# A change to a kernel

A Trainium2 kernel in Tile. Each change is traced through the code before it is run; then its result is given, and at the end why.

## The inputs

From the reference program:

~~~python
D_MODEL = 1024
BATCH = 1
SEQ = 512
DEPTH = 2
N_EVEN = (DEPTH + 1) // 2
N_ODD = DEPTH // 2
A_CHUNK = 128
A_GROUPS = 4
A_WIDTH = D_MODEL // 2
A_GROUP_DIM = A_WIDTH // A_GROUPS
B_HEADS = 8
B_NOPE = 64
B_ROPE = 32
B_VDIM = 64
B_Q_RANK = 384
B_KV_RANK = 256
B_BLOCK = 128
B_WIDTH = B_HEADS * B_VDIM
ROPE_THETA = 10000.0
EVEN_IN = 2 * A_WIDTH + B_Q_RANK + B_KV_RANK + B_ROPE
C_HEADS = 4
C_DK = D_MODEL // 2 // C_HEADS
C_DV = D_MODEL // C_HEADS
C_GATE_RANK = 16
C_GATE_TAU = 16.0
C_CHUNK = 64
ODD_IN = 2 * C_HEADS * C_DK + 2 * C_HEADS * C_DV + C_GATE_RANK
D_FF = 4 * D_MODEL
ALPHA = (2.0 * DEPTH) ** 0.25
BETA = (8.0 * DEPTH) ** -0.25
LN_EPS = 1e-5
kernel_name = "hybrid_gmlp_mla_gla_deepnorm"
_drawn_inputs = setup_inputs
def setup_inputs(seed: int = 0) -> dict:
    key = jax.random.key(seed)
    ks = jax.random.split(key, 26)
    def nrm(k, shape, scale):
        return jax.random.normal(k, shape, jnp.float32) * scale
    def gain(k, shape):
        return 1.0 + nrm(k, shape, 0.02)
    d = D_MODEL
    return {
        "x": nrm(ks[0], (BATCH, SEQ, d), 1.0),
        "positions": jnp.broadcast_to(jnp.arange(SEQ, dtype=jnp.int32), (BATCH, SEQ)),
        "ln1_g": gain(ks[1], (DEPTH, d)),
        "ln1_b": nrm(ks[2], (DEPTH, d), 0.02),
        "ln2_g": gain(ks[3], (DEPTH, d)),
        "ln2_b": nrm(ks[4], (DEPTH, d), 0.02),
        "w_in_even": nrm(ks[5], (N_EVEN, d, EVEN_IN), d ** -0.5),
        "a_w_s": nrm(ks[6], (N_EVEN, A_GROUPS, A_CHUNK, A_CHUNK), A_CHUNK ** -0.5),
        "a_b_s": 1.0 + nrm(ks[7], (N_EVEN, A_GROUPS, A_CHUNK), 0.1),
        "a_ln_g": gain(ks[8], (N_EVEN, A_GROUPS, A_GROUP_DIM)),
        "a_ln_b": nrm(ks[9], (N_EVEN, A_GROUPS, A_GROUP_DIM), 0.02),
        "b_q_norm": gain(ks[10], (N_EVEN, B_Q_RANK)),
        "b_kv_norm": gain(ks[11], (N_EVEN, B_KV_RANK)),
        "b_w_uq": nrm(ks[12], (N_EVEN, B_Q_RANK, B_HEADS * (B_NOPE + B_ROPE)), B_Q_RANK ** -0.5),
        "b_w_ukv": nrm(ks[13], (N_EVEN, B_KV_RANK, B_HEADS * (B_NOPE + B_VDIM)), B_KV_RANK ** -0.5),
        "w_out_even": nrm(ks[14], (N_EVEN, A_WIDTH + B_WIDTH, d), BETA * (A_WIDTH + B_WIDTH) ** -0.5),
        "w_in_odd": nrm(ks[15], (N_ODD, d, ODD_IN), d ** -0.5),
        "c_w_gate": nrm(ks[16], (N_ODD, C_GATE_RANK, C_HEADS * C_DK), C_GATE_RANK ** -0.5),
        "c_b_gate": nrm(ks[17], (N_ODD, C_HEADS * C_DK), 0.1),
        "c_ln_g": gain(ks[18], (N_ODD, C_DV)),
        "c_ln_b": nrm(ks[19], (N_ODD, C_DV), 0.02),
        "w_out_odd": nrm(ks[20], (N_ODD, C_HEADS * C_DV, d), BETA * (C_HEADS * C_DV) ** -0.5),
        "w_ff1": nrm(ks[21], (DEPTH, d, D_FF), d ** -0.5),
        "w_ff2": nrm(ks[22], (DEPTH, D_FF, d), BETA * D_FF ** -0.5),
    }
def setup_inputs(seed=0):
    import zlib
    import numpy as np
    out = dict(_drawn_inputs(seed))
    spreads = {}
    factors = {'a_b_s': 3.214,
     'a_ln_g': 34.892,
     'a_ln_b': 31.459,
     'b_q_norm': 8.0,
     'b_kv_norm': 8.0,
     'c_b_gate': 6.236,
     'c_ln_g': 26.301,
     'c_ln_b': 25.96}
    for name, (base, spread) in spreads.items():
        noise = np.random.default_rng([zlib.crc32(name.encode()), seed]).standard_normal(out[name].shape)
        drawn = base * np.exp(spread * noise) if base else spread * noise
        out[name] = __import__('jax').numpy.asarray(drawn.astype(out[name].dtype))
    for name, factor in factors.items():
        out[name] = (out[name] * factor).astype(out[name].dtype)
    return out
~~~

## The kernel

This version passes the check below. Parts that the changes do not touch are left out, as marked.

~~~python
import itertools
import math
from collections import deque
from contextlib import ExitStack
import numpy as np
import concourse.bass as bass
import concourse.tile as tile
from concourse import mybir
from concourse._compat import with_exitstack
F32 = mybir.dt.float32
F32R = mybir.dt.float32r
I32 = mybir.dt.int32
# ... lines 13 to 15 left out
P = 128
D = 1024
S = 512
NT = S // P
KD = D // P
DFF = 4 * D
# ... lines 22 to 38 left out
WG = 1024
def two_pi_parts():
    rest, parts = 2.0 * math.pi, []
    for _ in range(3):
# ... lines 43 to 45 left out
        parts.append(c)
        rest -= c
    return parts + [float(np.float32(rest))]
class Fill:
# ... lines 50 to 53 left out
    def add(self, gen, w):
        self.q.append(gen)
        self.left += w
        return gen
    def _step(self):
        try:
            c = next(self.q[0])
# ... lines 61 to 79 left out
def trunk(ctx: ExitStack, tc: tile.TileContext, a: dict, out: bass.AP):
    nc = tc.nc
    ctx.enter_context(tc.manual_schedule(engines={mybir.EngineType.PE}))
    const = ctx.enter_context(tc.tile_pool(name="const", bufs=1))
    wp = ctx.enter_context(tc.tile_pool(name="wp", bufs=8))
    sm = ctx.enter_context(tc.tile_pool(name="sm", bufs=6))
    ps = ctx.enter_context(tc.tile_pool(name="ps", bufs=1, space=bass.MemoryType.PSUM))
    XH = const.tile([P, KD, S], F32R, name="XH")
    XL = const.tile([P, KD, S], F32R, name="XL")
# ... lines 89 to 95 left out
    cycle = itertools.cycle(["mm", "sc", "mm", "sc", "mm", "o"])
    def bank(name, tag=None):
        tag = tag or next(cycle)
        return ps.tile([P, 512], F32, tag=tag, name=name, bufs=BANKS[tag])
    def granule(src, kb, cols, pool=wp, raw=None):
        n = kb * cols
        if raw is None:
            raw = wp.tile([P, WG], F32, tag="raw", name="raw", bufs=3)
        hi = pool.tile([P, WG], F32R, tag="whi", name="whi")
        lo = pool.tile([P, WG], F32R, tag="wlo", name="wlo")
        nc.sync.dma_start(raw[:, :n].rearrange("p (k c) -> p k c", k=kb), src.rearrange("(k p) c -> p k c", p=P))
        nc.scalar.copy(hi[:, :n], raw[:, :n])
        nc.vector.tensor_tensor(lo[:, :n], raw[:, :n], hi[:, :n].bitcast(F32), ALU.subtract)
        v = lambda x: x[:, :n].rearrange("p (k c) -> p k c", k=kb)
        return v(hi), v(lo)
    def weave(a, b, n):
        live = True
        while live:
            live = False
            for g, m in ((b, 1), (a, n)):
                for _ in range(m):
                    c = next(g, None)
                    if c is None:
                        break
                    live = True
                    yield c
    def granules(w, r0, rows, kb, cols, pool=wp):
        return [granule(w[r:r + kb * P, cols], kb, cols.stop - cols.start, pool) for r in range(r0, r0 + rows, kb * P)]
    def mm3(acc, lh, ll, rh, rl, first, last):
        nc.tensor.matmul(acc, lh, rh, start=first, stop=False)
        nc.tensor.matmul(acc, lh, rl, start=False, stop=False)
        nc.tensor.matmul(acc, ll, rh, start=False, stop=last)
    def split(hi, lo, src):
        nc.scalar.copy(hi, src)
        nc.vector.tensor_tensor(lo, src, hi.bitcast(F32), ALU.subtract)
    def rsqrt_(var, n, eps=LN_EPS):
# ... lines 132 to 135 left out
        nc.vector.tensor_scalar(v, var, eps, None, ALU.add)
        nc.vector.tensor_scalar(w, var, eps, -0.5, ALU.add, ALU.mult)
        nc.vector.tensor_scalar(y.bitcast(I32), v.bitcast(I32), -0.5, MAGIC_RSQRT, ALU.mult, ALU.add)
        for _ in range(3):
# ... lines 140 to 144 left out
            nc.vector.scalar_tensor_tensor(y, t, 1.5, y, ALU.add, ALU.mult)
        return y
    def tb(t):
        return slice(t * P, (t + 1) * P)
    def to_xT(src, k0, nk, t):
        for k in range(0, nk, 4):
            m = min(4, nk - k)
            pt = bank("xt", "tp")
            for j in range(m):
                nc.tensor.transpose(pt[:, j * P:(j + 1) * P], src[:, (k + j) * P:(k + j + 1) * P], ident)
            split(XH[:, k0 + k:k0 + k + m, tb(t)], XL[:, k0 + k:k0 + k + m, tb(t)],
                  pt[:, :m * P].rearrange("p (k c) -> p k c", k=m))
# ... lines 157 to 159 left out
    def new_stats():
        return [sm.tile([P, 2, 6], F32, tag="st", name="st", bufs=8) for _ in range(NT)]
    def add_cols(t, cols, acc, first, stats=()):
        x = XN[:, t, cols]
        nc.vector.scalar_tensor_tensor(x, x, ALPHA if first else 1.0, acc, ALU.mult, ALU.add)
        n = (cols.stop - cols.start) // max(1, len(stats))
        for i, st in enumerate(stats):
            nc.vector.bn_stats(st, x[:, i * n:(i + 1) * n])
    def add_half(t, n, acc, first, stats):
        add_cols(t, slice(n * 512, (n + 1) * 512), acc, first, [stats[t][:, n]] if stats else ())
    def ln_block(t, stats):
# ... lines 171 to 173 left out
        nc.vector.scalar_tensor_tensor(x, x, mv[:, 0:1], LG, ALU.subtract, ALU.mult)
        rs = rsqrt_(mv[:, 1:2], 1)
        nc.vector.scalar_tensor_tensor(x, x, rs, LB, ALU.mult, ALU.add)
    def ln_store(t, stats):
# ... lines 178 to 183 left out
        nc.vector.tensor_scalar(w, mv[:, 1:2], LN_EPS, -0.5, ALU.add, ALU.mult)
        for c in (slice(0, 512), slice(512, D)):
            nc.vector.scalar_tensor_tensor(x[:, c], x[:, c], mv[:, 0:1], LG[:, c], ALU.subtract, ALU.mult)
        nc.vector.reciprocal(y, q)
        nc.vector.tensor_scalar(z, y, y, w, ALU.mult, ALU.mult)
        nc.vector.scalar_tensor_tensor(rs, z, 1.5, y, ALU.add, ALU.mult)
        for c in (slice(0, 512), slice(512, D)):
            nc.vector.scalar_tensor_tensor(x[:, c], x[:, c], rs, LB[:, c], ALU.mult, ALU.add)
            nc.sync.dma_start(out[tb(t), c], x[:, c])
    def norms(mm, stats, bt=None):
        for t in range(NT):
            mm(t, 0, 0, KD)
            yield
# ... lines 197 to 199 left out
            mm(t, 1, 6, KD)
            ln_block(t, stats[t])
            yield
    def block_T(t):
        to_xT(XN[:, t, :], 0, KD, t)
    def act_stat(acc, lh, ll, g, per, ks, last):
        for k in ks:
            wh, wl = g[k // per]
            mm3(acc, lh[k], ll[k], wh[:, k % per], wl[:, k % per], k == 0, k == last)
    def in_order():
        return tc.manual_schedule(engines={mybir.EngineType.DVE})
    def xblk(t):
        return [XH[:, k, tb(t)] for k in range(KD)], [XL[:, k, tb(t)] for k in range(KD)]
    HALF_S, HK_, GF = S // 2, KD // 2, 2 * P
    PRODUCTS = {"P1": ("A11", "B11"), "P2": ("A12", "B21"), "p3": ("s4", "B22"), "p4": ("A22", "t4"),
                "p5": ("s1", "t1"), "p6": ("s2", "t2"), "p7": ("s3", "t3")}
    ff_T = {}
    def ff(layer, hp, fp, xp, out_proj, prefetch):
        w1, w2 = a["w_ff1"][layer], a["w_ff2"][layer]
        NG = DFF // 2 // GF
        lo_t, hi_t = slice(0, HALF_S), slice(HALF_S, S)
# ... lines 221 to 259 stand in the diff
        raws, got_w = {}, {}
# ... lines 261 to 268 stand in the diff
                raws[g, m] = raw
                nc.sync.dma_start(raw.rearrange("p (k c) -> p k c", k=HK_), w1v(*BLOCK[m], g))
        def sum1(g, n):
            if n in SUM and (g, n) not in raws:
# ... lines 273 to 288 stand in the diff
        def load2(c, n, half):
            r = half * 2048 + c * GF
            raw = wp.tile([P, WG], F32, tag="raw", name="raw", bufs=3)
            nc.sync.dma_start(raw.rearrange("p (k c) -> p k c", k=2),
                              w2[r:r + GF, n * 512:(n + 1) * 512].rearrange("(k p) c -> p k c", p=P))
# ... lines 294 to 308 stand in the diff
            nc.vector.tensor_tensor(r, r, r, ALU.mult)
            nc.vector.tensor_tensor(f(hl), r, f(hh).bitcast(F32), ALU.subtract)
# ... lines 311 to 330 stand in the diff
            X = LB[:, g % 2 * 512:(g % 2 + 1) * 512]
            bk = lambda z: banks[g, z]
            hq.setdefault(g, {})
            def step(name, needs, fn):
                if name not in done and needs <= done:
# ... lines 336 to 342 stand in the diff
                nc.vector.tensor_tensor(bk("c"), X, bk("c"), ALU.subtract)
                relu2(g, 0, 1, bk("c"))
            def c21():
                nc.vector.tensor_tensor(bk("d"), bk("d"), V, ALU.subtract)
                relu2(g, 1, 0, bk("d"))
            step("p1s", {"P1"}, lambda: nc.scalar.copy(V, bk("a")))
            step("V", {"p1s", "p6"}, lambda: nc.vector.tensor_tensor(V, bk("b"), V, ALU.subtract))
            step("X", {"V", "p5"}, lambda: nc.vector.tensor_tensor(X, V, bk("e"), ALU.subtract))
            step("C11", {"P2"}, lambda: relu2(g, 0, 0, bk("a")))
# ... lines 352 to 378 stand in the diff
        def upto(n, loads=None):
            while at["load"] < min(len(wseq), n + (LOADS if loads is None else loads)):
                w = wseq[at["load"]]
                at["load"] += 1
                (load2(*w[1:]) if w[0] == "w2" else load1(*w))
            while at["terms"] < min(len(wseq), n):
                w = wseq[at["terms"]]
                i = at["terms"]
# ... lines 387 to 411 stand in the diff
                st = sm.tile([P, 4, 6], F32, tag="st", name="st", bufs=8)
# ... lines 413 to 424 stand in the diff
            stats, accs = new_stats(), {}
# ... lines 426 to 432 stand in the diff
                pass
        (close_final if layer == DEPTH - 1 else close_blocks)()
        return got
    def even_mixer(mp):
        w_in = a["w_in_even"][0]
        KT = XN[:B_QK].rearrange("p t (h s) -> p (t h) s", s=S)
        V = mp.tile([P, NT, B_HEADS, B_VDIM], F32, name="V")
        UT = mp.tile([P, 4, S], F32, name="UT")
        GQ = mp.tile([P, 640], F32, name="GQ")
        AG, AB, CM = LG[:, :A_WIDTH], LG[:, A_WIDTH:], LB[:, 512:]
        BS = GQ[:, :512].rearrange("p (g t) -> p g t", g=A_GROUPS)
        WST = mp.tile([P, A_GROUPS, P], F32, name="WST")
        POSI = mp.tile([P, NT], I32, name="POSI")
        POS = mp.tile([P, NT], F32, name="POS")
        INV = mp.tile([P, HALF], F32, name="INV")
        ANG = mp.tile([P, NT, HALF], F32, name="ANG")
        KR_ = mp.tile([P, NT, HALF], F32, name="KRD")
        SIN = mp.tile([P, NT, HALF], F32, name="SIN")
        COS = mp.tile([P, NT, HALF], F32, name="COS")
        c0 = 2 * A_WIDTH
        def load_x(t):
# ... lines 454 to 457 left out
        gkv = [granule(w_in[r:r + 2 * P, c0 + 384:c0 + 672], 2, 288, raw=UT[:, 0:2].rearrange("p f s -> p (f s)") if r == 6 * P else None)
# ... lines 459 to 465 left out
        def angles():
# ... lines 467 to 469 left out
            nc.vector.tensor_scalar(KR_, ANG, 1.0 / (2.0 * math.pi), MAGIC_ROUND, ALU.mult, ALU.add)
            nc.vector.tensor_scalar(KR_, KR_, -MAGIC_ROUND, None, ALU.add)
            for c in two_pi_parts():
                nc.vector.scalar_tensor_tensor(ANG, KR_, -c, ANG, ALU.mult, ALU.add)
# ... lines 474 to 476 left out
            nc.vector.tensor_scalar(ANG, ANG, -1.0, math.pi / 2.0, ALU.mult, ALU.add)
            nc.scalar.activation(COS, ANG, AF.Sin)
        def rope(dst, src, t, h):
            x = src.rearrange("p h (two d) -> p h two d", two=2)
# ... lines 481 to 487 left out
            nc.vector.tensor_tensor(o[:, :, 0], m1[:, :h, 0], m2[:, :h, 1], ALU.subtract)
            nc.vector.tensor_tensor(o[:, :, 1], m1[:, :h, 1], m2[:, :h, 0], ALU.add)
        chs = [mp.tile([P, 5, P], F32R, tag="ch", name="ch", bufs=NT) for _ in range(NT)]
        cls = [mp.tile([P, 5, P], F32R, tag="cl", name="cl", bufs=NT) for _ in range(NT)]
        cns, krs = {}, []
        def latent(t, g, k0, nk, n):
            acc = bank("c", "mm")
# ... lines 495 to 500 left out
            nc.vector.scalar_tensor_tensor(cn[:, :r], acc[:, :r], rs, GQ[:, k0 * P:k0 * P + r], ALU.mult, ALU.mult)
            if k0:
                kr = mp.tile([P, 1, B_ROPE], F32, tag="kr", name="kr", bufs=NT)
                rope(kr, acc[:, r:n].unsqueeze(1), t, 1)
                krs.append(kr)
            cns[t, k0] = cn
        def latent_T(t, k0, nk):
            pt = bank("ct", "tp")
            cn = cns.pop((t, k0))
            for j in range(nk):
                nc.tensor.transpose(pt[:, j * P:(j + 1) * P], cn[:, j * P:(j + 1) * P], ident)
            split(chs[t][:, k0:k0 + nk], cls[t][:, k0:k0 + nk], pt[:, :nk * P].rearrange("p (k c) -> p k c", k=nk))
# ... lines 513 to 516 left out
        def gelu2(dst, x):
            g = mp.tile([P, S], F32, tag="gl", name="gl", bufs=2)
            nc.scalar.activation(g, x, AF.Square, scale=math.sqrt(0.044715))
            nc.vector.scalar_tensor_tensor(g, g, 1.0, x, ALU.add, ALU.mult)
            nc.scalar.activation(g, g, AF.Tanh, scale=math.sqrt(2.0 / math.pi))
            nc.vector.scalar_tensor_tensor(dst, g, 1.0, x, ALU.add, ALU.mult)
        def u_gen(f, g):
            acc = bank("u", "mm")
            jc = slice(f % 2 * P, (f % 2 + 1) * P)
            for k in range(KD):
                wh, wl = g[k // 4]
                mm3(acc, wh[:, k % 4, jc], wl[:, k % 4, jc], XH[:, k], XL[:, k], k == 0, k == KD - 1)
                if k == KD - 1:
                    gelu2(UT[:, f], acc)
                yield 0.64
        vgs, ybs = {}, {}
        def v_gen(t, g):
            acc = bank("v", "mm")
            xh, xl = xblk(t)
            for k in range(KD):
                act_stat(acc, xh, xl, g, 2, [k], KD - 1)
                if k == KD - 1:
                    v_norm(t, acc)
                yield 0.64
        def v_norm(t, acc):
# ... lines 542 to 549 left out
            for i in range(A_GROUPS):
                ag = AG[:, i * P:(i + 1) * P]
                ab = AB[:, i * P:(i + 1) * P]
                nc.vector.scalar_tensor_tensor(vg[:, i], vg[:, i], mv[:, i, 0:1], ag, ALU.subtract, ALU.mult)
                nc.vector.scalar_tensor_tensor(vg[:, i], vg[:, i], rs[:, i:i + 1], ab, ALU.mult, ALU.add)
            vgs[t] = vg
        def mix(t):
            acc = bank("mix", "mm")
# ... lines 558 to 560 left out
            nc.vector.tensor_tensor(ya, acc.rearrange("p (g t) -> p g t", g=A_GROUPS), BS, ALU.add)
            nc.vector.scalar_tensor_tensor(ya, UT[:, :, tb(t)], 0.5, ya, ALU.mult, ALU.mult)
            split(XH[:, 0:4, tb(t)], XL[:, 0:4, tb(t)], ya)
        def y_T(t):
            to_xT(ybs[t], 4, 4, t)
        def mix_gen(t):
            mix(t)
            yield 0.9
        def yT_gen(t):
            y_T(t)
            yield 0.45
        qns, kns, qts = {}, {}, {}
        def kv_gen(t):
            kn = kns[t] = mp.tile([P, B_HEADS, B_QK], F32, tag="kn", name="kn", bufs=1)
            nc.gpsimd.tensor_copy(kn[:, :, B_NOPE:], krs[t].broadcast_to([P, B_HEADS, B_ROPE]))
            for n in range(2):
                acc = bank("kv", "mm")
                wh, wl = ukv[n]
                for k in range(2):
                    mm3(acc, chs[t][:, 3 + k], cls[t][:, 3 + k], wh[:, k], wl[:, k], k == 0, k == 1)
                av = acc.rearrange("p (h d) -> p h d", h=4)
                nc.scalar.copy(kn[:, 4 * n:4 * n + 4, :B_NOPE], av[:, :, :B_NOPE])
                nc.vector.tensor_copy(V[:, t, 4 * n:4 * n + 4, :], av[:, :, B_NOPE:])
                yield 1.28
        def q_gen(t):
            qn = qns[t] = mp.tile([P, B_HEADS, B_QK], F32, tag="qn", name="qn", bufs=1)
            for n in range(2):
                acc = bank("q", "mm")
                for k in range(3):
                    wh, wl = uq[n][k // 2]
                    mm3(acc[:, :384], chs[t][:, k], cls[t][:, k], wh[:, k % 2], wl[:, k % 2], k == 0, k == 2)
                av = acc[:, :384].rearrange("p (h d) -> p h d", h=4)
                nc.scalar.copy(qn[:, 4 * n:4 * n + 4, :B_NOPE], av[:, :, :B_NOPE])
                rope(qn[:, 4 * n:4 * n + 4, B_NOPE:], av[:, :, B_NOPE:], t, 4)
                yield 1.44
        def head_T(dst, src):
            for n in range(2):
                pt = bank("qkt", "tp")
                for j in range(4):
                    nc.tensor.transpose(pt[:B_QK, j * P:(j + 1) * P], src[:, 4 * n + j, :], ident)
                nc.scalar.copy(dst[:, 4 * n:4 * n + 4, :], pt[:B_QK].rearrange("p (k c) -> p k c", k=4))
                yield 0.43
        def kT_gen(t):
            yield from head_T(KT[:, :, tb(t)], kns[t])
        def qT_gen(t):
            qt = qts[t] = mp.tile([P, B_HEADS, P], F32, tag="qt", name="qt", bufs=3)
            yield from head_T(qt[:B_QK], qns[t])
        prs, pTs, os, dens = {}, {}, {}, {}
        def scores(t, h):
# ... lines 610 to 612 left out
            sc = bank("sc", "sc")
            nc.tensor.matmul(sc[:, :N], qts[t][:B_QK, h, :], KT[:, h, :N], start=True, stop=True)
            pr = prs[t, h] = mp.tile([P, S], F32, tag="pr", name="pr", bufs=3)
            mx = sm.tile([P, 1], F32, tag="mx", name="mx")
            nc.vector.tensor_tensor_reduce(pr[:, :N], sc[:, :N], CM[:, S - N:], scale=B_QK ** -0.5, scalar=-3.0e38,
                                           op0=ALU.add, op1=ALU.max, accum_out=mx)
            nc.vector.tensor_scalar(mx, mx, -1.0, None, ALU.mult)
            nc.scalar.activation(pr[:, :N], pr[:, :N], AF.Exp, bias=mx, accum_out=dens[t][:, h:h + 1])
        def probs_T(t, h):
            N = (t + 1) * P
            pr = prs.pop((t, h))
            pt = bank("pt", "tp")
            for j in range(t + 1):
                nc.tensor.transpose(pt[:, j * P:(j + 1) * P], pr[:, j * P:(j + 1) * P], ident)
            pT = pTs[t, h] = mp.tile([P, S], F32, tag="pT", name="pT", bufs=2)
            nc.scalar.copy(pT[:, :N], pt[:, :N])
        def weighted(t, h):
            if h == 0:
                os[t] = bank("o", "o").rearrange("p (h d) -> p h d", h=B_HEADS)
            pT = pTs.pop((t, h))
# ... lines 633 to 641 left out
        def heads_of(t):
            return itertools.chain(kT_gen(t), qT_gen(t))
        idle = mp.tile([P, P], F32, tag="cn", name="idle", bufs=3)
        nc.vector.memset(idle, 0.0)
        def warm(n):
            acc = bank("warm", "o")
# ... lines 648 to 662 left out
        gq = granules(w_in, 0, D, 2, slice(c0, c0 + 384))
# ... lines 664 to 670 left out
        gu = {0: granules(w_in, 0, D, 4, slice(0, 256))}
        ukv = [granule(a["b_w_ukv"][0][:, n * 512:(n + 1) * 512], 2, 512) for n in range(2)]
        uq = [[granule(a["b_w_uq"][0][k0 * P:(k0 + nk) * P, n * 384:(n + 1) * 384], nk, 384)
               for k0, nk in ((0, 2), (2, 1))] for n in range(2)]
# ... lines 675 to 678 left out
        WS = mp.tile([P, A_GROUPS, P], F32, tag="ya", name="ws", bufs=2)
# ... lines 680 to 684 left out
        wst = bank("wst", "tp")
        for g in range(A_GROUPS):
            nc.tensor.transpose(wst[:, g * P:(g + 1) * P], WS[:, g], ident)
        nc.scalar.copy(WST.rearrange("p g t -> p (g t)"), wst)
        cq_Ts = map(cq_T, (1, 2, 3))
        for g, n in ((kv_gen(0), None), (cq_Ts, 1), (u0, 3), (q_gen(0), None), (cq_Ts, 1), (u0, None), (cq_Ts, 1),
                     (weave(heads_of(0), u1, 1), None)):
            for _ in itertools.islice(g, n):
                pass
        steps = [(t, h) for t in range(NT) for h in range(B_HEADS)]
        def u_later(f):
            if f == 2:
                gu[2] = granules(w_in, 0, D, 4, slice(256, 512))
# ... lines 698 to 751 left out
    def out_proj_even(left):
        mix, y_T, gs0, accs = left
# ... lines 754 to 762 left out
    def odd_mixer(mp, v0_granules):
# ... lines 764 to 768 left out
        WGR = LG[:3 * R2, :S]
# ... lines 770 to 776 left out
        def nat_gen(dst, c0, n, ts, g, gated):
            for t in ts:
                acc = bank("vg", "sc")
                xh, xl = xblk(t)
                d = dst[:, t, n * 512:(n + 1) * 512]
                for k in range(KD):
                    act_stat(acc, xh, xl, g, 2, [k], KD - 1)
                    if k == KD - 1 and gated:
                        th = mp.tile([P, S], F32, tag="e", name="th", bufs=3)
                        nc.scalar.activation(th, acc, AF.Tanh, scale=0.5)
                        nc.vector.scalar_tensor_tensor(d, th, 1.0, acc, ALU.add, ALU.mult)
                    elif k == KD - 1:
                        nc.scalar.copy(d, acc)
                    if k == KD - 1:
                        done.add((gated, t, n))
                    yield 0.64
        def nat(dst, c0, n, gated=False, ts=range(NT), g=None):
            g = g or granules(w_in, 0, D, 2, slice(c0 + n * 512, c0 + (n + 1) * 512))
            yield from nat_gen(dst, c0, n, ts, g, gated)
        qks = {}
        def qk_gen(h):
            kq = qks[h] = mp.tile([P, 2 * S + 2 * WIDE[0]], F32, tag="kq", name="kq", bufs=2)
            for dst, c0, scale in ((kq[:, S:2 * S], h * P, C_DK ** -0.5), (kq[:, :S], HK + h * P, 1.0)):
                wh, wl = granule(w_in[:, c0:c0 + P], KD, P)
                acc = bank("qk", "sc")
                for k in range(KD):
                    mm3(acc, wh[:, k], wl[:, k], XH[:, k], XL[:, k], k == 0, k == KD - 1)
                    if k == KD - 1:
                        nc.scalar.mul(dst, acc, scale)
                    yield 0.64
        bs = {}
        def gates(wz):
            es = []
            for h in range(C_HEADS):
                lg = bank("lg", ("mm", "mm", "mm", "o")[h])
                nc.tensor.matmul(lg, wz[:, h * P:(h + 1) * P], wz[:, S:], start=True, stop=True)
                e = mp.tile([P, S], F32, tag="b", name="b", bufs=C_HEADS)
                la = mp.tile([P, S], F32, tag=("at", "qb", "kh", "at")[h], name="la", bufs=3)
                nc.scalar.activation(e, lg, AF.Abs, bias=BG[:, h:h + 1])
                nc.vector.tensor_scalar(la, lg, BG[:, h:h + 1], 0.0, ALU.add, ALU.min)
                nc.scalar.activation(e, e, AF.Exp, scale=-1.0)
                es.append((e, la))
            for h, (e, la) in enumerate(es):
                nc.scalar.activation(e, e, AF.Ln, bias=1.0)
                nc.vector.tensor_tensor(la, la, e, ALU.subtract)
                nc.vector.tensor_tensor_scan(e, RST, la, 0.0, ALU.mult, ALU.add)
# ... lines 823 to 825 left out
        def chunk_steps(h):
            kq, b = qks[h], bs[h]
            k_, q = kq[:, :S], kq[:, S:2 * S]
            at = mp.tile([P, NT, P], F32, tag="at", name="at", bufs=3)
            nc.gpsimd.memset(at, 0.0)
            pd = bank("pd", "tp")
            for c in range(NT):
                nc.tensor.matmul(pd[:, tb(c)], k_[:, tb(c)], q[:, tb(c)], start=True, stop=True)
            def prepare(H):
                nb = S // (2 * H)
                v4 = lambda z: z.rearrange("p (n two k) -> p n two k", two=2, k=H)
                bm = v4(b)[:, :, 0, H - 1:H].broadcast_to([P, nb, H])
                e = mp.tile([P, S], F32, tag="e", name="e", bufs=3)
                nc.vector.tensor_tensor(v4(e)[:, :, 0], bm, v4(b)[:, :, 0], ALU.subtract)
                nc.vector.tensor_tensor(v4(e)[:, :, 1], v4(b)[:, :, 1], bm, ALU.subtract)
                nc.scalar.activation(e, e, AF.Exp, scale=SC)
                x = mp.tile([P, S], F32, tag="xl", name="xl", bufs=2)
                src = kq[:, :2 * (S + H)].rearrange("p (two r) -> p two r", two=2)[:, :, :S]
                src = src.rearrange("p two (n m) -> p n two m", m=2 * H)[:, :, :, :H]
                nc.vector.tensor_tensor(v4(x), v4(e), src, ALU.mult)
                return x
            def multiply(H, x):
# ... lines 848 to 856 left out
                pl = bank("pl", "tp")
# ... lines 858 to 867 left out
            for H in WIDE + NARROW:
                x = prepare(H)
                yield
# ... lines 871 to 873 left out
            qb = mp.tile([P, S], F32, tag="qb", name="qb", bufs=3)
            e = mp.tile([P, S], F32, tag="e", name="e", bufs=3)
# ... lines 876 to 880 left out
            e2 = mp.tile([P, S], F32, tag="e", name="e2", bufs=3)
            nc.vector.tensor_tensor(c4(e2), bl.broadcast_to([P, NT, P]), c4(b), ALU.subtract)
            nc.scalar.activation(e2, e2, AF.Exp, scale=SC)
            nc.vector.tensor_tensor(e2, e2, k_, ALU.mult)
            yield
            multiply(*prev)
            yield
            pt = bank("kh", "tp")
            for c in range(NT - 1):
                nc.tensor.transpose(pt[:, tb(c)], e2[:, tb(c)], ident)
            kh = mp.tile([P, NT, P], F32, tag="kh", name="kh", bufs=3)
            nc.scalar.copy(kh[:, :NT - 1].rearrange("p c d -> p (c d)"), pt[:, :(NT - 1) * P])
            heads[h] = (at, qb, kh, ebl)
        def head_out(h, tag="mm"):
            at, qb, kh, ebl = heads[h]
            hv = slice(h * C_DV, (h + 1) * C_DV)
            st = None
            for c2 in range(0, NT, 2):
                op = bank("o1", tag).rearrange("p (c d) -> p c d", c=2)
                bst = sm.tile([P, 2, 6], F32, tag="bs", name="bs")
                mv = sm.tile([P, 2, 2], F32, tag="mv2", name="mv2")
                for c in (c2, c2 + 1):
                    o = op[:, c - c2]
                    sn = None
                    if c < NT - 1:
                        u = bank("su", "o")[:, :C_DV]
# ... lines 907 to 910 left out
                        else:
                            nc.vector.scalar_tensor_tensor(sn, st, ebl[:, c:c + 1], u, ALU.mult, ALU.add)
# ... lines 913 to 918 left out
                    yield 1.28 if 0 < c < NT - 1 else 0.85
# ... lines 920 to 927 left out
                nc.vector.tensor_tensor(z, z, bc(CB), ALU.add)
                while (True, c2 + 1, h // 2) not in done:
                    yield 0.0
# ... lines 931 to 933 left out
        for _ in range(2 * KD):
            next(v0)
        block_T(NT - 1)
        for _ in range(KD):
            next(v0)
# ... lines 939 to 944 left out
        mraw = wp.tile([P, WG], F32, tag="raw", name="mraw", bufs=3)
# ... lines 946 to 949 left out
        zraw = wp.tile([P, WG], F32, tag="raw", name="zraw", bufs=3)[:, :KD * C_GATE_RANK]
        zraw = zraw.rearrange("p (k c) -> p k c", k=KD)
        zw = wp.tile([P, WG], F32R, tag="whi", name="zw")[:, :3 * KD * R2]
        zw = zw.rearrange("p (k r two c) -> p k r two c", k=KD, r=3, two=2)
        wz = wp.tile([P, WG], F32R, tag="wlo", name="wz")[:3 * R2]
        shp = [P, KD, 3, C_GATE_RANK]
        nc.sync.dma_start(zraw, w_in[:, o_zg:].rearrange("(k p) c -> p k c", p=P))
        nc.scalar.copy(zw[:, :, :, 0], zraw.unsqueeze(2).broadcast_to(shp))
        nc.vector.tensor_tensor(zw[:, :, :, 1], zraw.unsqueeze(2).broadcast_to(shp), zw[:, :, :, 0].bitcast(F32), ALU.subtract)
        nc.scalar.copy(wz[:, :S], WGR)
        nc.vector.tensor_tensor(wz[2 * R2:, :S], WGR[2 * R2:], wz[2 * R2:, :S].bitcast(F32), ALU.subtract)
        acc = bank("zg", "sc")[:3 * R2]
        for k in range(KD):
            for x in (XH, XL):
                nc.tensor.matmul(acc, zw[:, k].rearrange("p r two c -> p (r two c)"), x[:, k],
                                 start=k == 0 and x is XH, stop=k == KD - 1 and x is XL)
        nc.scalar.copy(wz[:, S:], acc)
        nc.vector.tensor_tensor(wz[R2:2 * R2, S:], acc[R2:2 * R2], wz[R2:2 * R2, S:].bitcast(F32), ALU.subtract)
        fill.add(qk_gen(0), 10.2)
# ... lines 969 to 973 left out
        fill.add(v0, 5.1)
        fill.add(qk[1], 10.2)
        fill.add(nat(V, 2 * HK, 1), 20.5)
        fill.add(qk[2], 10.2)
        fill.add(nat(G, 2 * HK + HV, 0, True), 20.5)
        ho0 = fill.add(weave(qk[3], head_out(0), 4), 14.5)
        g1w = weave(g1, head_out(1), 4)
        fill.add(g1w, 24.8)
        fill.run(2.5)
        for h in range(C_HEADS):
# ... lines 984 to 987 left out
            for _ in chunk_steps(h):
                fill.run(SLOT)
        for _ in weave(g1w, head_out(2), 3):
            pass
        return head_out, G
    def out_proj_odd(left):
        head_out, G = left
        w = a["w_out_odd"][0]
        gs = [granules(w, 0, D, 2, slice(n * 512, (n + 1) * 512)) for n in range(2)]
        stats = new_stats()
        accs = {}
        def y_T(t, h0, nh):
            to_xT(G[:, t, h0 * C_DV:(h0 + nh) * C_DV], 2 * h0, 2 * nh, t)
        def part(t, n):
            acc = bank("op", "mm")
            for k in range(4):
                act_stat(acc, *xblk(t), gs[n], 2, [k], KD - 1)
                yield 0.64
            accs[t, n] = acc, 4
        def early():
            y_T(0, 0, 2)
            yield 0.43
            y_T(1, 0, 2)
            yield 0.43
            yield from part(0, 0)
            y_T(2, 0, 2)
            yield 0.43
            y_T(3, 0, 2)
            yield 0.43
            yield from part(1, 0)
            yield from part(0, 1)
        for _ in weave(early(), head_out(3, "sc"), 2):
            pass
        load_ln(a["ln1_g"][1], a["ln1_b"][1])
        steps = out_steps(gs, stats, accs)
        with in_order():
            y_T(0, 2, 2)
            y_T(1, 2, 2)
            next(steps)
            y_T(2, 2, 2)
            y_T(3, 2, 2)
        return steps
    v0_cols = 2 * C_HEADS * C_DK
    load_v0 = lambda: granules(a["w_in_odd"][0], 0, D, 2, slice(v0_cols, v0_cols + 512))
    with tc.tile_pool(name="m0", bufs=1) as mp:
# ... lines 1033 to 1044 stand in the diff
    i = np.arange(P)
    causal = np.zeros((P, S), np.float32)
    causal[:, S - P:] = np.where(i[None, :] <= i[:, None], 0.0, NEG)
    masks = np.zeros((P, 5, P), np.float32)
    s, t = i[:, None], i[None, :]
    masks[:, 0] = (s // WIDE[-1] < t // WIDE[-1]) | (s == t)
    for n, H in enumerate(NARROW):
        masks[:, n + 1] = (s // (2 * H) == t // (2 * H)) & (s % (2 * H) < H) & (t % (2 * H) >= H)
    reset = np.ones(S, np.float32)
    reset[::P] = 0.0
    inv = (ROPE_THETA ** (-np.arange(HALF, dtype=np.float64) / HALF)).astype(np.float32)
    return {"c_ident": np.eye(P, dtype=np.float32), "c_causal": causal, "c_masks": masks.reshape(P, 5 * P), "c_reset": reset, "c_inv": inv}
_INS = ["x", "positions", "ln1_g", "ln1_b", "ln2_g", "ln2_b", "w_in_even", "a_w_s", "a_b_s", "a_ln_g", "a_ln_b",
        "b_q_norm", "b_kv_norm", "b_w_uq", "b_w_ukv", "w_out_even", "w_in_odd", "c_w_gate", "c_b_gate", "c_ln_g",
        "c_ln_b", "w_out_odd", "w_ff1", "w_ff2"]
def kernel(**inputs):
    import concourse.bacc as bacc
    from concourse.bass_utils import run_bass_kernel_spmd
    nc = bacc.Bacc("TRN2", target_bir_lowering=False, num_devices=1, dynamic_dma_scratch_size=1024)
    arrays, args = {}, {}
    consts = shape_constants()
# ... lines 1066 to 1069 left out
    out = nc.dram_tensor("out_0", (1, S, D), F32, kind="ExternalOutput").ap()
# ... lines 1071 to 1074 left out
~~~

## The check

Each version is built for the chip and then run in the instruction-level simulator with its race detector on. The run must end, and the outputs must be finite and agree with the reference within bounds. A version can fail by a data race, a semaphore race, a deadlock, NaN or inf, wrong values, a read of memory that it has not written, or a refusal by the build. The simulator fills memory that was never written with NaN and refuses most reads of bytes that still belong to an earlier tile. Tile gives a tile its slot at its first write; tiles of one tag take their slots in the order in which the code first writes them, while other ready work may be reordered; a deadlock over slots is found when the kernel is built.

## Change 1, to the kernel above

~~~diff
--- before.py
+++ after.py
@@ -221,39 +221,44 @@
         lo_k, hi_k = slice(0, HK_), slice(HK_, KD)
         ops = {"A11": (XH[:, lo_k, lo_t], XL[:, lo_k, lo_t]), "A12": (XH[:, hi_k, lo_t], XL[:, hi_k, lo_t]),
                "A22": (XH[:, hi_k, hi_t], XL[:, hi_k, hi_t]), "s1": (XH[:, lo_k, hi_t], XL[:, lo_k, hi_t])}
-        for n in ("s2", "s3", "s4"):
-            ops[n] = (xp.tile([P, HK_, HALF_S], F32R, tag=n + "h", name="sh"),
-                      xp.tile([P, HK_, HALF_S], F32R, tag=n + "l", name="sl"))
         xr = {}
-        def operand(n, t, src):
+        a21 = (XH[:, lo_k, hi_t], XL[:, lo_k, hi_t])
+        ops["A21"] = a21
+        def operand(n, t, src, which=(0, 1)):
             h, l = (z[:, :, (t % 2) * P:(t % 2 + 1) * P] for z in ops[n])
-            split(h, l, src)
+            src = src.rearrange("p (k c) -> p k c", k=HK_)
+            if 0 in which:
+                nc.scalar.copy(h, src)
+            if 1 in which:
+                nc.vector.tensor_tensor(l, src, h.bitcast(F32), ALU.subtract)
         def x_T(t):
-            v = lambda z: z.rearrange("p (k c) -> p k c", k=HK_)
-            pts = []
+            if t < 2:
+                xs = [fp.tile([P, S], F32, tag="x", name="xr", bufs=4) for _ in range(2)]
+            else:
+                xs = xp.tile([P, WG], F32, tag="cr", name="xr2", bufs=4)
+                xs = [xs[:, :S], xs[:, S:]]
             for h in range(2):
                 pt = bank("xt", "tp")
                 for j in range(HK_):
                     nc.tensor.transpose(pt[:, tb(j)], XN[:, t, (h * HK_ + j) * P:(h * HK_ + j + 1) * P], ident)
-                pts.append(pt)
-            if t < 2:
-                for h, pt in enumerate(pts):
-                    xr[t, h] = fp.tile([P, S], F32, tag="q", name="xr")
-                    nc.scalar.copy(xr[t, h], pt)
-                    operand(("A11", "A12")[h], t, v(pt))
-                return
-            s1, s2 = (fp.tile([P, S], F32, tag="q", name="sx") for _ in range(2))
-            s3, s4 = xr[t - 2, 0], xr[t - 2, 1]
-            nc.vector.tensor_tensor(s3, s3, pts[0], ALU.subtract)
-            nc.scalar.copy(s1, pts[1])
-            nc.vector.tensor_tensor(s1, s1, pts[0], ALU.subtract)
-            nc.vector.tensor_tensor(s2, s3, pts[1], ALU.add)
-            operand("s1", t, v(s1))
-            operand("s3", t, v(s3))
-            nc.vector.tensor_tensor(s4, s2, s4, ALU.subtract)
-            operand("s2", t, v(s2))
-            operand("s4", t, v(s4))
-            operand("A22", t, v(pts[1]))
+                xr[t, h] = xs[h]
+                nc.scalar.copy(xs[h], pt)
+                operand(f"A{1 + t // 2}{1 + h}", t, xs[h], (0, 1) if t < 2 else (0,))
+        def x_lo(t):
+            for h in range(2):
+                operand(f"A{1 + t // 2}{1 + h}", t, xr[t, h], (1,))
+        def x_sums():
+            for n in ("s2", "s3", "s4"):
+                ops[n] = (xp.tile([P, HK_, HALF_S], F32R, tag=n + "h", name="sh"),
+                          xp.tile([P, HK_, HALF_S], F32R, tag=n + "l", name="sl"))
+            for n, x, y, op in (("s3", (0, 0), (2, 0), ALU.subtract), ("s1", (2, 1), (2, 0), ALU.subtract),
+                                ("s2", (0, 0), (2, 1), ALU.add), ("s4", (2, 1), (0, 1), ALU.subtract)):
+                for t in range(2):
+                    i, j = xr[x[0] + t, x[1]], xr[y[0] + t, y[1]]
+                    to = i if n == "s3" else j
+                    nc.vector.tensor_tensor(to, i, j, op)
+                    operand(n, t, to)
+                yield
         ff_T["now"] = x_T
         w1v = lambda i, j, g: w1[i * 512:(i + 1) * 512, j * 2048 + g * GF:j * 2048 + (g + 1) * GF].rearrange(
             "(k p) c -> p k c", p=P)
@@ -261,8 +266,8 @@
         BLOCK = {"B11": (0, 0), "B12": (0, 1), "B22": (1, 1), "B21": (1, 0)}
         SUM = {"t1": ("B11", "B12"), "t3": ("B12", "B22"), "t2": ("t1", "B22"), "t4": ("t2", "B21")}
         def load1(g, n):
-            for m in {"B11": ("B11", "B12"), "B21": ("B21",), "t1" if g < 2 else "B22": ("B22",)}.get(n, ()):
-                if g < 2 and m in ("B21", "B22"):
+            for m in (n,) if g == 0 else {"B11": ("B11", "B12"), "B21": ("B21",), "B22": ("B22",)}.get(n, ()):
+                if g == 0 and m != "B22":
                     raw = wp.tile([P, WG], F32, tag="raw", name="raw", bufs=3)
                 else:
                     raw = xp.tile([P, WG], F32, tag="cr", name="cr", bufs=4)
@@ -273,16 +278,22 @@
                 x, y = SUM[n]
                 raws[g, n] = raws[g, x]
                 nc.vector.tensor_tensor(raws[g, n], raws[g, x], raws[g, y], ALU.add)
-        def terms1(g, n, early):
+        def pair(spare=None):
+            if spare is not None:
+                return [xp.tile([P, WG], F32R, tag=t, name="ws", **({"bufs": 4} if t == "cr" else {})) for t in spare]
+            return wp.tile([P, WG], F32R, tag="whi", name="whi"), wp.tile([P, WG], F32R, tag="wlo", name="wlo")
+        EARLY = {"B11": ("s2h", "s2l"), "B21": ("s3h", "s3l"), "B12": ("s4h", "s4l")}
+        LAST = [("s4h", "s4l"), ("s3h", "s3l"), ("s2h", "s2l"), ("cr", "cr")]
+        def terms1(g, n):
             sum1(g, n)
             raw = raws[g, n]
-            if early:
+            if (g, n) == (0, "B22"):
                 his = [hp.tile([P, HK_, P], F32R, tag="hh", name="wh") for _ in range(2)]
                 los = [hp.tile([P, HK_, P], F32R, tag="hl", name="wl") for _ in range(2)]
                 for j in range(2):
                     split(his[j], los[j], raw.rearrange("p (k c) -> p k c", k=HK_)[:, :, tb(j)])
             else:
-                hi, lo = wp.tile([P, WG], F32R, tag="whi", name="whi"), wp.tile([P, WG], F32R, tag="wlo", name="wlo")
+                hi, lo = pair(EARLY[n] if g == 0 else None)
                 split(hi, lo, raw)
                 his, los = ([z.rearrange("p (k c) -> p k c", k=HK_)[:, :, tb(j)] for j in range(2)] for z in (hi, lo))
             got_w[g, n] = his, los
@@ -294,15 +305,18 @@
             raws["w2", c, n, half] = raw
         def terms2(c, n, half):
             raw = raws.pop(("w2", c, n, half))
-            hi, lo = wp.tile([P, WG], F32R, tag="whi", name="whi"), wp.tile([P, WG], F32R, tag="wlo", name="wlo")
+            hi, lo = pair(LAST[(c - NG + 2) * 2 + half] if c >= NG - 2 and n == 1 else None)
             split(hi, lo, raw)
             v = lambda x: x.rearrange("p (k c) -> p k c", k=2)
             got_w["w2", c, n, half] = v(hi), v(lo)
         hq = {}
+        turns = itertools.cycle("xq")
+        def scratch(g):
+            return fp.tile([P, S], F32, name="r", **({"tag": "x", "bufs": 4} if g and next(turns) == "x" else {"tag": "q"}))
         def relu2(g, i, j, src, into=None):
             hh = hp.tile([P, 2, HALF_S], F32R, tag="hh", name="hh")
             hl = hp.tile([P, 2, HALF_S], F32R, tag="hl", name="hl")
-            r = into if into is not None else fp.tile([P, S], F32, tag="q", name="r")
+            r = into if into is not None else scratch(g)
             f = lambda z: z.rearrange("p j t -> p (j t)")
             nc.scalar.activation(r, src, AF.Relu)
             nc.scalar.activation(f(hh), r, AF.Square)
@@ -311,20 +325,29 @@
             hq[g][i, j] = hh, hl
         banks, state = {}, {}
         RELEASED = {"P1": "a", "P2": "a", "p3": "c", "p4": "d", "p5": "e", "p6": "b", "p7": "d"}
+        def mul(acc, op, w, first):
+            xh, xl = ops[op]
+            his, los = w
+            for j in range(2):
+                d = acc[:, j * HALF_S:(j + 1) * HALF_S]
+                for k in range(HK_):
+                    for i, (l, r) in enumerate(((his[j][:, k], xh[:, k]), (his[j][:, k], xl[:, k]), (los[j][:, k], xh[:, k]))):
+                        nc.tensor.matmul(d, l, r, start=first and j == k == i == 0, stop=j == 1 and k == HK_ - 1 and i == 2,
+                                         skip_group_check=True)
+        def plain(i, j, k):
+            hq.setdefault(0, {})
+            if k == 0:
+                banks[0, i, j] = bank("f1")
+            mul(banks[0, i, j], f"A{i + 1}{k + 1}", got_w[0, f"B{k + 1}{j + 1}"], k == 0)
+            if k == 1:
+                relu2(0, i, j, banks[0, i, j])
         def product(g, n):
             first = (g, RELEASED[n]) not in banks
             if first:
                 banks[g, RELEASED[n]] = bank("f1")
             acc = banks[g, RELEASED[n]]
             op, w = PRODUCTS[n]
-            xh, xl = ops[op]
-            his, los = got_w.pop((g, w))
-            for j in range(2):
-                d = acc[:, j * HALF_S:(j + 1) * HALF_S]
-                for k in range(HK_):
-                    for i, (l, r) in enumerate(((his[j][:, k], xh[:, k]), (his[j][:, k], xl[:, k]), (los[j][:, k], xh[:, k]))):
-                        nc.tensor.matmul(d, l, r, start=first and j == k == i == 0, stop=j == 1 and k == HK_ - 1 and i == 2,
-                                         skip_group_check=True)
+            mul(acc, op, got_w.pop((g, w)), first)
             done = state.setdefault(g, set())
             done.add(n)
             V = LG[:, g % 2 * 512:(g % 2 + 1) * 512]
@@ -336,7 +359,7 @@
                     done.add(name)
                     fn()
             def c22():
-                r = fp.tile([P, S], F32, tag="q", name="c22")
+                r = scratch(g)
                 nc.vector.tensor_tensor(r, X, bk("d"), ALU.subtract)
                 relu2(g, 1, 1, r, r)
             def c12():
@@ -352,27 +375,30 @@
             step("C22", {"X", "p7"}, c22)
             step("C12", {"X", "p3"}, c12)
             step("C21", {"V", "C22", "p4"}, c21)
-        def ff2_mm(c, t, n, acc, k0, k1):
+        def ff2_half(c, n, t):
+            acc = bank("f2")
             i, tc_ = t // 2, slice(t % 2 * P, (t % 2 + 1) * P)
-            for k in range(k0, k1):
+            for k in range(4):
                 hh, hl = hq[c][i, k // 2]
                 wh, wl = got_w["w2", c, n, k // 2]
                 mm3(acc, hh[:, k % 2, tc_], hl[:, k % 2, tc_], wh[:, k % 2], wl[:, k % 2], k == 0, k == 3)
-        def ff2_half(c, n, t):
-            acc = bank("f2")
-            ff2_mm(c, t, n, acc, 0, 4)
             add_half(t, n, acc, c == 0, None)
-        FIRST = ("P1", "P2", "p5", "p7", "p6", "p3", "p4")
         LATER = ("P1", "p3", "p5", "p7", "p6", "P2", "p4")
-        slots = [(g, n) for n in FIRST[:2] for g in range(2)] + [(g, n) for g in range(2) for n in FIRST[2:]]
-        wseq = [(g, n) for n in ("B11", "B21") for g in range(2)]
-        wseq += [(g, n) for g in range(2) for n in ("t1", "t3", "t2", "B22", "t4")]
-        for c in range(NG):
-            slots += [("w2", c, n, t) for n in range(2) for t in range(NT)] if c < NG - 1 else []
-            wseq += [("w2", c, n, h) for n in range(2) for h in range(2)]
-            if c + 2 < NG:
-                slots += [(c + 2, n) for n in LATER]
-                wseq += [(c + 2, n) for n in ("B11", "B22", "t1", "t3", "t2", "B21", "t4")]
+        slots, wseq = [], []
+        def put_group(g):
+            slots.extend((g, n) for n in LATER)
+            wseq.extend((g, n) for n in ("B11", "B22", "t1", "t3", "t2", "B21", "t4"))
+        def put_chunk(c):
+            slots.extend(("w2", c, n, t) for n in range(2) for t in range(NT))
+            wseq.extend(("w2", c, n, h) for n in range(2) for h in range(2))
+        wseq += [(0, n) for n in ("B11", "B21", "B12", "B22")]
+        put_chunk(0)
+        put_group(1)
+        for c in range(1, NG - 2):
+            put_group(c + 1)
+            put_chunk(c)
+        put_group(NG - 1)
+        wseq += [("w2", c, n, h) for n in range(2) for c in (NG - 2, NG - 1) for h in range(2)]
         place = {w: i for i, w in enumerate(wseq)}
         at = {"load": 0, "terms": 0}
         LOADS, TERMS = 6, 6
@@ -387,25 +413,41 @@
                 at["terms"] += 1
                 if i + 1 < at["load"] and wseq[i + 1][0] != "w2":
                     sum1(*wseq[i + 1])
-                (terms2(*w[1:]) if w[0] == "w2" else terms1(*w, i < 4))
+                (terms2(*w[1:]) if w[0] == "w2" else terms1(*w))
         todo = 0
         for _ in out_proj:
             todo += 1
             upto(min(todo, 4), 2)
+        for n, (i, j, k) in enumerate(itertools.product(range(2), repeat=3)):
+            upto(4 + max(0, n - 1))
+            plain(i, j, k)
+            if n == 1:
+                x_T(NT - 1)
+                x_lo(NT - 2)
+                x_lo(NT - 1)
+        sums = x_sums()
         for i, s in enumerate(slots):
             if s[0] == "w2":
                 need = max(place["w2", s[1], s[2], 1], place["w2", s[1], s[2], 0])
-                upto(min(need + 1 + TERMS, need + 1 + 2 * (s[3] + 1)))
+                if s[1] == 0:
+                    next(sums, None)
+                    upto(max(need + 1, 8 + i // 2))
+                else:
+                    upto(min(need + 1 + TERMS, need + 1 + 2 * (s[3] + 1)))
                 ff2_half(s[1], s[2], s[3])
                 continue
-            upto(place[s[0], PRODUCTS[s[1]][1]] + 1 + (TERMS if i > 3 else i))
+            upto(place[s[0], PRODUCTS[s[1]][1]] + 1 + min(TERMS, 2 + s[0]))
             product(*s)
-            if i == 0:
-                x_T(NT - 1)
         upto(len(wseq))
         load_ln(a["ln2_g"][layer], a["ln2_b"][layer])
         got = prefetch() if prefetch else None
-        c = NG - 1
+        def close_mm(t, n, acc, o, m, k0, k1):
+            i, tc_ = t // 2, slice(t % 2 * P, (t % 2 + 1) * P)
+            for k in range(k0, k1):
+                c = NG - 2 + k // 4
+                hh, hl = hq[c][i, k // 2 % 2]
+                wh, wl = got_w["w2", c, n, k // 2 % 2]
+                mm3(acc, hh[:, k % 2, tc_], hl[:, k % 2, tc_], wh[:, k % 2, o:o + m], wl[:, k % 2, o:o + m], k == 0, k == KD - 1)
         def close_final():
             for t in range(NT):
                 last = t == NT - 1
@@ -413,12 +455,7 @@
                 for cols in (slice(0, 512), slice(512, 768), slice(768, D)) if last else (slice(0, 512), slice(512, D)):
                     m = cols.stop - cols.start
                     acc = bank("f2")[:, :m]
-                    i, tc_ = t // 2, slice(t % 2 * P, (t % 2 + 1) * P)
-                    n, o = cols.start // 512, cols.start % 512
-                    for k in range(4):
-                        hh, hl = hq[c][i, k // 2]
-                        wh, wl = got_w["w2", c, n, k // 2]
-                        mm3(acc, hh[:, k % 2, tc_], hl[:, k % 2, tc_], wh[:, k % 2, o:o + m], wl[:, k % 2, o:o + m], k == 0, k == 3)
+                    close_mm(t, cols.start // 512, acc, cols.start % 512, m, 0, KD)
                     add_cols(t, cols, acc, False, [st[:, i] for i in range(cols.start // 256, cols.stop // 256)])
                 ln_store(t, st)
         def close_blocks():
@@ -426,7 +463,7 @@
             def mm(t, n, k0, k1):
                 if k0 == 0:
                     accs[n] = bank("f2")
-                ff2_mm(c, t, n, accs[n], k0 // 2, k1 // 2)
+                close_mm(t, n, accs[n], 0, 512, k0, k1)
                 if k1 == KD:
                     add_half(t, n, accs[n], False, stats)
             for _ in norms(mm, stats):
@@ -1033,12 +1070,12 @@
         left = even_mixer(mp)
         with in_order():
             steps = out_proj_even(left)
-    with (tc.tile_pool(name="h0", bufs=8) as hp, tc.tile_pool(name="f0", bufs=6) as fp,
+    with (tc.tile_pool(name="h0", bufs=8) as hp, tc.tile_pool(name="f0", bufs=2) as fp,
           tc.tile_pool(name="x0", bufs=1) as xp, in_order()):
         v0 = ff(0, hp, fp, xp, steps, load_v0)
     with tc.tile_pool(name="m1", bufs=1) as mp:
         steps = out_proj_odd(odd_mixer(mp, v0))
-    with (tc.tile_pool(name="h1", bufs=8) as hp, tc.tile_pool(name="f1", bufs=6) as fp,
+    with (tc.tile_pool(name="h1", bufs=8) as hp, tc.tile_pool(name="f1", bufs=2) as fp,
           tc.tile_pool(name="x1", bufs=1) as xp, in_order()):
         ff(1, hp, fp, xp, steps, None)
 def shape_constants():
~~~

### Trace

1. Hunks in order.
 - (a) ff operands: the early allocation of s2–s4 goes and `ops["A21"]` is added. `x_T` keeps the raw transposes in fp tag "x" (4 slots) for t<2, and in xp tag "cr" (4 slots, shared) for t>=2. `x_lo` and `x_sums` are new.
 - (b) `load1`: group 0 loads each block, three into "raw" and B22 into "cr". Every later group uses "cr".
 - (c) `pair`, `EARLY`, `LAST`: weight pairs placed on s2h..s4l or "cr".
 - (d) `terms1`, `terms2`, `scratch`, `relu2`: tags q and x.
 - (e) `mul`, `plain`: group 0 becomes eight plain products.
 - (f) new `slots` and `wseq` orders.
 - (g) the main loops: `upto(4 + max(0, n - 1))`, `x_T(NT - 1)` at n==1, and the sums inside chunk 0.
 - (h) close: the last two chunks are accumulated together (`close_mm`).
 - (i) fp bufs 6 becomes 2.

2. Space. fp was 6 × 2 KiB = 12 KiB; it is now q 2 × 2 KiB plus x 4 × 2 KiB = 12 KiB. In xp, s2h..s4l stay 6 × 4 KiB ([P,1024] equals [P,4,256]) and cr stays 4 × 4 KiB. There is no growth, so this closes.

3. Do the sums keep their values? s3: xr[t,0] − xr[2+t,0] = A11 − A21, written in place to xr[t,0]. s1: A22 − A21, into xr[2+t,0]. s2: s3 + A22, into xr[2+t,1]. s4: s2 − A12, into xr[t,1]. The removed code formed the same four values. Each overwritten input is not wanted again in its old form, so this closes.

4. Plain products. `itertools.product(range(2), repeat=3)` gives (i,j,k). C_ij sums A_i1·B_1j and A_i2·B_2j, with `f"A{i + 1}{k + 1}"` and `f"B{k + 1}{j + 1}"`. `start` is true only at the first matmul of the bank. The Trainium skill's PSUM page says that this clears the written-bits of the whole bank on the quadrants written, so the j=1 columns overwrite and later matmuls add. A21 shares XH/XL[lo_k, hi_t] with s1. s1 is written in `x_sums`, after all eight plains in the code, and Tile tracks that write-after-read. XL of hi_t is written by `x_lo` at n==1 and read first at n=4. This closes.

5. Order of weights: `wseq` indices 0..3 = (0,B11),(0,B21),(0,B12),(0,B22); 4..7 = the w2 pieces of chunk 0; 8 = (1,B11); 9 = (1,B22); then t1, t3, t2, B21, t4 of group 1. In-place sums: at index 9, `sum1` forms t1 in B11's raw tile, after B11's own terms at index 8. The values are sound.

6. Tag "cr", four slots. Who writes it, and in which order? x_T(2) takes one tile. It must have run before the plain loop, because `x_lo(NT - 2)` reads `xr[2, h]` and no printed call in the loop makes it; the calling line is left out, but the key must exist. (0,B22) takes one: `if g == 0 and m != "B22"` sends it to the else branch.

7. Group 1 loads. At n=0 `upto(4)` runs, and its load bound is `n + LOADS` = 4 + 6 = 10, so loads 0..9 are emitted. Index 8 is `load1(1, "B11")`, whose list is ("B11","B12"): two cr tiles. Index 9 is (1,"B22"): one cr tile. All three are emitted before `x_T(NT - 1)`, which comes at n==1 and takes another cr tile, `xr2`.

8. Count at x_T(3). The cr tiles first written in code order are xr2(2) and B22(0) (in either order), then B11(1), B12(1), B22(1), then xr2(3): six tiles on four slots, so two releases are needed before xr2(3). Which can occur?
 - B22(0): its last readers are the `split` calls of `terms1(0,"B22")`, index 3, emitted by `upto(4)` before. It is released, and B22(1) takes that slot.
 - xr2(2): read by `x_lo(2)` and by `x_sums`, the last time in s4. All the sums come later.
 - B11(1): becomes t1, t2 and t4 in place, and is read until the terms of t4.
 - B12(1): read until the terms of t3.
 - B22(1): read until the sum t2.
 No second release is available.

9. Can the later work that would release a slot run first? `with ... in_order()` puts DVE in code order during `ff`. The DVE stream holds `x_lo(3)`, which reads xr[3], before index 8's terms, before `sum1(1,"t1")` and before every instruction of `x_sums`. xr[3] is first written by `nc.scalar.copy(xs[h], pt)`, which waits for a cr slot. So DVE stops at `x_lo(3)`, and each of the four holders in step 8 needs DVE instructions behind it. That is a closed cycle.

10. Could xr2(3) be written before B22(1)? Tiles of one tag are first written in code order, which rules it out. Suppose it were allowed: the slots would then hold xr2(2), xr2(3), B11(1) and B12(1). At n=7 `upto(10)` emits terms index 9, whose DVE subtraction reads raw B22(1), still in front of `sums = x_sums()` in DVE order. B22(1) would wait for xr2 or B12 to be released, both behind that subtraction. The cycle closes either way.

11. Remaining places, briefly.
 - hp: B22(0) takes two hh and two hl; hq of two neighbouring groups takes 4 + 4 = 8, and older ones have had their chunk emitted. Closes.
 - `LAST`: s4 is requested at the P2 slot, after p3 has used s4; s3 at the p4 slot, after p7; s2 and cr only in `upto(len(wseq))`. Closes.
 - wp at the tail: four n=0 pairs plus four `load_v0` pairs make eight. Closes.
 - PSUM: a group takes five banks, each freed by steps already emitted. Closes.

12. Weighing. The arithmetic, the aliasing and the space hold. The one fault is in tag "cr": group 1's three early loads and the two long-held `xr2` tiles need five live slots out of four, while DVE is held to code order. It does not depend on data or timing and is met in the first `ff`, so the build should report a slot deadlock before anything is simulated.

Verdict before the run: it deadlocks (chance of passing: 4 in 100).

### Result

The version deadlocked.

~~~text
DeadlockException: Deadlock detected!
Tile raw_2471 (needed by I-2472, InstDMACopy from kernel.py::303) is waiting for a slot of tag 'raw' (without tag= or offset=, a tile's tag is its name) of pool 'wp' (bufs=3); all of that tag's slots are held by raw_2278, raw_2311, raw_2469.
Tile xr2_2535 (needed by I-2541, InstTensorCopy from kernel.py::245) is waiting for a slot of tag 'cr' of pool 'x0' (bufs=4); all of that tag's slots are held by cr_2473, cr_2475, cr_2477, xr2_2429.
If the tiles on a line above must be live at the same time, raise bufs= for their tag or give some of them another tag.
  line 1108, in kernel: with tile.TileContext(nc) as tc:
~~~

## Trying a fix

Steps 7 to 10 found it: xr2_2535 is step 8's xr2(3), shut out by xr2_2429, xr2(2), and cr_2473, cr_2475, cr_2477, group 1's loads. raw_2471 waits behind the same DVE stop. Repair: load group 1 after x_T(3), and defer index 9's terms past s4.

~~~diff
--- before.py
+++ after.py
@@ -420,5 +420,5 @@
             upto(min(todo, 4), 2)
         for n, (i, j, k) in enumerate(itertools.product(range(2), repeat=3)):
-            upto(4 + max(0, n - 1))
+            upto(min(8, 4 + max(0, n - 1)), 4 if n < 2 else None)
             plain(i, j, k)
             if n == 1:
~~~

Loads stop at index 7 until xr2(3) is written. Both xr2 tiles, B11(1) and B12(1) then fill four slots; B22(1) takes one that s4 releases. The cap of 8 leaves index 9's terms to `8 + i // 2` at i = 4, one slot after s4. Space is unchanged and wp holds at most eight pairs. The remaining risk is a second fault, in left-out lines or at the new close, that the deadlock hid. Chance of passing: 85 in 100.

The patched version passed the check.

The run confirms that the deadlock is gone, and the check met no second fault behind it; the version was not run on a chip. The patch cures the fault and gives up the early emission of group 1's loads, and of the terms of indices 8 and 9 inside the plain loop. By the count, a cap of 9 would also have kept index 9 behind s4. The load bound and the cap were not run apart, and that xr2_2429 comes from `x_T(2)` rests on a left-out call.

## Why change 1 failed

The rule comes from the check's text: a tile takes its slot at its first write, and tiles of one tag are first written in code order. So a tile whose slot must be freed by DVE work behind its own first reader on DVE, with `in_order()` in force, can never be written.

Before the change `x_T` kept its copies in fp tag "q", outside the "cr" tag that `load1` fills, so no lookahead of loads could shut them out.

On a chip. The build stops while the instructions are being ordered, so no program exists and nothing reaches a chip.

The trace in hindsight. Steps 7 to 9 decided it and hold: the tag and the holders are those of the message, and the stopped DVE, which the message does not name, follows from the printed code. Step 6 inferred a call of `x_T(2)` in left-out lines from the printed reader `x_lo(NT - 2)`, and the message fits it. Step 10's order, xr2(3) ahead of B22(1), is the one that the patched version takes; the cap of 8 removes the `upto(10)` that step 10 names, and the order without that cap was not run. The trace did not foresee the waiting `raw` tile, which the same stalled DVE explains. The failing build settled none of step 11; the pass of the patched version showed no fault in those places.

To carry over. When long-lived tiles are put under a tag that a prefetcher also fills, count the tiles live at the furthest lookahead against `bufs`, and check whether each holder's last reader stands, on an engine held to code order, behind work that needs the waiting tile.
